# A change to a kernel

A Trainium2 kernel in raw Bass. Each change is traced through the code before it is run; then its result is given, and at the end why.

## The inputs

From the reference program:

~~~python
D_MODEL = 1024
BATCH = 1
SEQ = 512
DEPTH = 2
N_MIXERS = 2
D_FF = 2816
EPS = 1e-6
A_HEADS = 4
A_DK = 128
A_DV = 256
A_QK = A_HEADS * A_DK
A_V = A_HEADS * A_DV
A_CONV = 4
A_CHUNK = 64
A_PROJ = 2 * A_QK + 2 * A_V + 2 * A_HEADS
B_HEADS = 4
B_DH = 128
B_DV = 2 * B_DH
B_QK = B_HEADS * 2 * B_DH
B_V = B_HEADS * B_DV
B_PROJ = 2 * B_QK + B_V
ROPE_THETA = 500000.0
ROPE_DIM = B_DH // 4
Q_BLOCK = 128
N_A = (DEPTH + 1) // 2
N_B = DEPTH // 2
kernel_name = "hybrid_mlstm_diffattn_macaron_adaln"
_drawn_inputs = setup_inputs
def setup_inputs(seed: int = 0) -> dict:
    key = jax.random.key(seed)
    ks = jax.random.split(key, 24)
    f32 = jnp.float32
    def nrm(k, shape, scale):
        return jax.random.normal(k, shape, f32) * scale
    x = nrm(ks[0], (BATCH, SEQ, D_MODEL), 1.0)
    c = nrm(ks[1], (BATCH, D_MODEL), 1.0)
    offs = jax.random.randint(ks[2], (BATCH, 1), 0, 1024, dtype=jnp.int32)
    positions = (offs + jnp.arange(SEQ, dtype=jnp.int32)[None, :]).astype(jnp.int32)
    ada_w = nrm(ks[3], (DEPTH, D_MODEL, 9 * D_MODEL), 0.3 * D_MODEL ** -0.5)
    ada_base = jnp.zeros((DEPTH, 3, 3, D_MODEL), f32).at[:, :, 2, :].set(1.0)
    ada_b = (ada_base + nrm(ks[4], (DEPTH, 3, 3, D_MODEL), 0.02)).reshape(DEPTH, 9 * D_MODEL)
    norm_g = 1.0 + nrm(ks[5], (DEPTH, 3, D_MODEL), 0.02)
    ffn_w13 = nrm(ks[6], (DEPTH, 2, D_MODEL, 2 * D_FF), D_MODEL ** -0.5)
    ffn_w2 = nrm(ks[7], (DEPTH, 2, D_FF, D_MODEL), D_FF ** -0.5)
    a_w_in = nrm(ks[8], (N_A, D_MODEL, A_PROJ), D_MODEL ** -0.5)
    a_conv_w = nrm(ks[9], (N_A, A_CONV, 2 * A_QK), A_CONV ** -0.5)
    a_conv_b = nrm(ks[10], (N_A, 2 * A_QK), 0.02)
    i_bias = nrm(ks[11], (N_A, A_HEADS), 0.1)
    f_bias = jnp.linspace(3.0, 6.0, A_HEADS, dtype=f32)[None, :] + nrm(ks[12], (N_A, A_HEADS), 0.1)
    a_b_if = jnp.concatenate([i_bias, f_bias], axis=-1)
    a_norm_g = 1.0 + nrm(ks[13], (N_A, A_V), 0.02)
    a_w_out = nrm(ks[14], (N_A, A_V, D_MODEL), A_V ** -0.5)
    b_w_in = nrm(ks[15], (N_B, D_MODEL, B_PROJ), D_MODEL ** -0.5)
    b_lam = nrm(ks[16], (N_B, 4, B_DH), 0.1)
    b_norm_g = 1.0 + nrm(ks[17], (N_B, B_DV), 0.02)
    b_w_out = nrm(ks[18], (N_B, B_V, D_MODEL), B_V ** -0.5)
    final_g = 1.0 + nrm(ks[19], (D_MODEL,), 0.02)
    return {"x": x, "c": c, "positions": positions, "ada_w": ada_w, "ada_b": ada_b,
            "norm_g": norm_g, "ffn_w13": ffn_w13, "ffn_w2": ffn_w2,
            "a_w_in": a_w_in, "a_conv_w": a_conv_w, "a_conv_b": a_conv_b, "a_b_if": a_b_if,
            "a_norm_g": a_norm_g, "a_w_out": a_w_out,
            "b_w_in": b_w_in, "b_lam": b_lam, "b_norm_g": b_norm_g, "b_w_out": b_w_out,
            "final_g": final_g}
def setup_inputs(seed=0):
    import zlib
    import numpy as np
    out = dict(_drawn_inputs(seed))
    spreads = {}
    factors = {'a_conv_b': 8.0, 'a_norm_g': 12.773, 'b_norm_g': 23.937, 'final_g': 7.907}
    for name, (base, spread) in spreads.items():
        noise = np.random.default_rng([zlib.crc32(name.encode()), seed]).standard_normal(out[name].shape)
        drawn = base * np.exp(spread * noise) if base else spread * noise
        out[name] = __import__('jax').numpy.asarray(drawn.astype(out[name].dtype))
    for name, factor in factors.items():
        out[name] = (out[name] * factor).astype(out[name].dtype)
    return out
~~~

## The kernel

This version passes the check below. Parts that the changes do not touch are left out, as marked.

~~~python
import math
from contextlib import ExitStack
import numpy as np
import concourse.bass as bass
from concourse import mybir
F32 = mybir.dt.float32
F32R = mybir.dt.float32r
I32 = mybir.dt.int32
ALU = mybir.AluOpType
ACT = mybir.ActivationFunctionType
AX = mybir.AxisListType
P = 128
D = 1024
S = 512
FF = 2816
KT = D // P
FT = FF // P
ST = S // P
HEADS = 4
DK = 128
DV = 256
TAPS = 4
EPS = 1e-6
LAYERS = 2
SUBS = 3 * LAYERS
# ... lines 26 to 30 left out
SLOTS = 4
RAWS = 2
W2_SPLIT = (6, 6, 5, 5)
W2_START = (0, 6, 12, 17)
N13 = 2 * FT
# ... lines 36 to 44 stand in the diff
U_F1 = U_A + UNITS_A
U_F2 = U_F1 + UNITS[1]
U_B = U_F2 + UNITS[2]
U_F3 = U_B + UNITS_B
U_FFN = (U_F0, U_F1, U_F2, U_F3)
# ... lines 50 to 58 stand in the diff
T_A = more_uses(T_F0, *[PLAIN[0] // 2] * 4)
T_A_OUT = more_uses(T_A, 8, 8, 8, 8)
T_F1 = more_uses(T_A_OUT, 2, 2, 3, 3)
T_F2 = more_uses(T_F1, *[PLAIN[1] // 2] * 4)
T_B = more_uses(T_F2, *[PLAIN[2] // 2] * 4)
T_B_OUT = more_uses(T_B, 10, 10, 18, 18)
T_F3 = more_uses(T_B_OUT, 2, 2, 3, 3)
T_FFN = (T_F0, T_F1, T_F2, T_F3)
# ... lines 67 to 75 left out
N_FFN = (0, 2, 3, 5)
WHOLE_FIRST = 3
SQUARES = (KT + 1, KT + 4, KT + 1, KT + 1, KT + 4, KT + 1)
SQ_BASE = tuple(sum(SQUARES[:r]) for r in range(SUBS))
ADD_BASE = tuple(SQ_BASE[r] + r for r in range(SUBS))
Q_F0 = 0
Q_A = Q_F0 + KT
# ... lines 83 to 85 left out
Q_B = Q_F2 + 2 * KT
Q_B_OUT = Q_B + 2 * KT
Q_F3 = Q_B_OUT + KT
Q_RESULT = Q_F3 + 2 * KT
Q_IN = (Q_F0, Q_A, Q_F1, Q_F2, Q_B, Q_F3, Q_RESULT)
# ... lines 91 to 94 left out
SLICES = 9 * LAYERS
# ... lines 96 to 98 left out
LATE_SLICES = ((3, 9), (9, 14), (14, 18))
MOST = 6
COLS = {}
# ... lines 102 to 108 left out
def two_pi_parts(step):
    rest, parts = step * TWO_PI, []
    for _ in range(4):
        scale = 2.0 ** (10 - math.floor(math.log2(rest)))
        part = math.floor(rest * scale) / scale
# ... lines 114 to 116 left out
def build_trunk(nc, x_rows, x_cols, c_row, cols, gate_bias, rope_rows, positions, ada, w13, w2, wa, wb, out):
    ctx = ExitStack()
    with ctx:
        def sem(name):
            return ctx.enter_context(nc.semaphore(name))
# ... lines 122 to 124 left out
        def place(name, shape, dt=F32):
            offset = top[0]
            top[0] += (int(np.prod(shape[1:])) * 4 + 31) // 32 * 32
            return at(name, shape, dt, offset)
        x_home = top[0]
        x = place("x", [P, KT, S])
        h_hi = place("h_hi", [P, KT, S], F32R)
        h_lo = place("h_lo", [P, KT, S], F32R)
# ... lines 133 to 135 left out
        mod = at("mod", [P, KT, S], F32, arena_home + 8192)
        w_hi = [place(f"w_hi{i}", [P, 1024], F32R) for i in range(SLOTS)]
        w_lo = [place(f"w_lo{i}", [P, 1024], F32R) for i in range(SLOTS)]
# ... lines 139 to 152 left out
        region_end = top[0]
        col = place("col", [P, N_COLS])
        ada_v = place("ada_v", [P, SLICES, KT])
# ... lines 156 to 174 left out
        rope_row = place("rope_row", [ROPE_DIM, 2])
        lam_mul = place("lam_mul", [P, 2])
# ... lines 177 to 182 stand in the diff
        row_inv = place("row_inv", [P, 2, 2])
        bg_col = place("bg_col", [P, 2])
        zero = at("zero", [P, S], F32R, sq_home)
        assert top[0] <= nc.sbuf_usable_end, (top[0], nc.sbuf_usable_end)
        def carve(parts, start, end):
            made = []
            for name, shape in parts:
                made.append(at(name, shape, F32, start))
                start += int(np.prod(shape[1:])) * 4
            assert start <= end, (parts, start - end)
            return made
        early_ada, x_tok, raw2, raw3 = carve(
# ... lines 195 to 200 stand in the diff
                  (ada_region, ada_region + 4096))
        t_hi = [at(f"t_hi{i}", [P, KT // 2, H2], F32R, t_home[i][0]) for i in range(4)]
        t_lo = [at(f"t_lo{i}", [P, KT // 2, H2], F32R, t_home[i][1]) for i in range(4)]
        x_copy = nc.dram_tensor("x_copy", (P, KT, S), F32, kind="Internal").ap()
        a_qk, a_v, a_o, a_h, neg_m, exp_m, a_ws0, a_ws1 = carve(
            [("a_qk", [P, 8, S]), ("a_v", [P, ST, 1024]), ("a_o", [P, 8, S]), ("a_h", [P, 8, S]),
             ("neg_m", [P, HEADS, S]), ("exp_m", [P, HEADS, S]), ("a_ws0", [P, S - P]), ("a_ws1", [P, S - P])],
            region, region_end)
        a_ws = (a_ws0, a_ws1)
        rows = at("rows", [HEADS, 8, S], F32, region + 3 * 16384)
# ... lines 211 to 232 left out
        raw_loaded = [sem(f"raw_loaded{i}") for i in range(2 * RAWS)]
        hi_ready = sem("hi_ready")
        lo_ready = sem("lo_ready")
        unit_done = sem("unit_done")
# ... lines 237 to 240 left out
        sq_added = sem("sq_added")
# ... lines 242 to 248 left out
        src_ready = sem("src_ready")
        act_hi_ready = sem("act_hi_ready")
        act_lo_ready = sem("act_lo_ready")
        g_hi_ready = sem("g_hi_ready")
        g_lo_ready = sem("g_lo_ready")
# ... lines 254 to 259 stand in the diff
        tap_ready = sem("tap_ready")
        tap_done = sem("tap_done")
# ... lines 262 to 345 left out
        def right_sum(t):
            rows, half = ((0, 0), (0, 1), (1, 1), (1, 0))[t]
            return mod[:, rows * KT // 2:(rows + 1) * KT // 2, tok(half)]
# ... lines 349 to 352 left out
        def late_tiles(p, o, m):
            first, more = 6 * o, 1 if p == 0 else 0
# ... lines 355 to 368 left out
        def tok(half):
            return slice(half * H2, (half + 1) * H2)
# ... lines 371 to 377 left out
            return fast_banks(j)[0][:, :, 0:H2]
        def up_halves(j):
# ... lines 380 to 386 stand in the diff
        def slot(tile, r):
            return tile[:, :].rearrange("p (a s) -> p a s", a=2) if r < 3 else tile[:, 0:512]
        block = ctx.enter_context(nc.Block())
        @block.sync
        def _(sp):
            def load_unit(u, src, n=1024, after=None):
                base, more = u
                if 2 <= base < 4:
                    sp.dma_start(early_raw[base - 2][:, :], src).then_inc(early_raw_loaded[base - 2], 16)
                    return
                if base in (4, 5):
                    sp.wait_ge(lo_ready, base - 4 + 1)
                elif after is not None:
                    sp.wait_ge(lo_ready, after)
                elif base > 5:
                    sp.wait_ge(lo_ready, base + more - RAWS + 1)
                sp.dma_start(raw[base % RAWS][:, 0:n], src).then_inc(raw_loaded[base % RAWS], 16)
            def load_ada(sl, k):
                a = ada_place(sl, k)
                if a >= len(FAST_TILES):
                    sp.wait_ge(ada_used, a - 3)
                elif a >= 2:
                    sp.wait_ge(ada_used, a - 1)
                else:
                    sp.wait_ge(lo_ready, 4)
                sp.dma_start(ada_buffer(a), ada[sl * KT + k])\
                  .then_inc(ada_loaded[a % 4], 16)
            def load13(p, n, more=0):
                load_unit((U_FFN[p] + n, 4 * more), w13[p * N13 + n + 4 * more])
            def load2(p, m, o, more=0, after=None):
                n, k0 = W2_SPLIT[m] * P, W2_START[m] * P
                load_unit((W_FFN[p] + 4 * o + m, 4 * more), w2[p * KT + o + more][:, k0:k0 + n], n, after)
# ... lines 419 to 431 stand in the diff
                        sp.dma_start(raw[buffer], w13[p * N13 + 2 * (PLAIN[p] + j) + part])\
                          .then_inc(raw_loaded[buffer], 16)
                if p == 0:
                    for m in range(4, 2 * PLAIN[p]):
                        load13(p, m)
                        if m == 5:
                            load_ada(*FAST_TILES[0])
                            load_ada(*FAST_TILES[1])
# ... lines 440 to 452 stand in the diff
                            if n + 2 < len(FAST_TILES):
                                load_ada(*FAST_TILES[n + 2])
                for m in range(4):
                    load2(p, m, 0, after=W - 2 * FAST_SLOTS + 3 if m < RAWS else None)
                sp.wait_ge(unit_done, W)
                sp.dma_start(x[:, :, :], x_copy if p else x_cols).then_inc(x_loaded, 16)
                if p == 2:
                    sp.wait_ge(product_made, FAST_BEFORE[p] + FAST[p])
                    sp.dma_start(pos_i[:, :], positions.broadcast_to([ROPE_DIM, S])).then_inc(pos_loaded, 16)
# ... lines 462 to 471 left out
            for j in range(ST):
                sp.dma_start(x_tok[:, j, :], x_rows[:, j, :]).then_inc(x_tok_loaded[j], 16)
            sp.dma_start(col[:, :], cols).then_inc(col_loaded, 16)
# ... lines 475 to 482 left out
            sp.wait_ge(av_done, HEADS)
# ... lines 484 to 495 left out
            sp.wait_ge(stored, 16 * 6)
        @block.gpsimd
        def _(pool):
# ... lines 499 to 504 left out
            pool.affine_select(out=ident[:, :], in_=ident[:, :], compare_op=ALU.not_equal, fill=1.0,
                               base=0, pattern=[[-1, P]], channel_multiplier=1).then_inc(pool_consts, 1)
            pool.affine_select(out=mask_st[:, :], in_=mask_st[:, :], compare_op=ALU.is_ge, fill=MASKED,
                               base=0, pattern=[[1, P]], channel_multiplier=-1).then_inc(pool_consts, 1)
            pool.affine_select(out=mask_ts[:, :], in_=mask_ts[:, :], compare_op=ALU.is_ge, fill=MASKED,
                               base=0, pattern=[[-1, P]], channel_multiplier=1).then_inc(pool_consts, 1)
            def first_low(u):
                pool.wait_ge(hi_ready, u + 1)
# ... lines 513 to 522 left out
            def spread_row(n, row, dst, ready, loaded):
                pool.wait_ge(ready, 1)
                pool.dma_start(row_copy[n], rows[:, row, :]).then_inc(row_stored, 16)
                pool.wait_ge(row_stored, 16 * (n + 1))
# ... lines 527 to 539 stand in the diff
                pe.matmul(bank, a_hi, b_hi, start=start, stop=False, skip_group_check=onto)
                pe.matmul(bank, a_hi, b_lo, start=False, stop=False, skip_group_check=onto)
                return pe.matmul(bank, a_lo, b_hi, start=False, stop=stop, skip_group_check=onto)
            def block_of(s, n):
                return w_hi[s][:, n * P:(n + 1) * P], w_lo[s][:, n * P:(n + 1) * P]
# ... lines 545 to 547 left out
            def unit(base, more, bank):
                pe.wait_ge(lo_ready, base + more + 1)
# ... lines 550 to 552 left out
                last.then_inc(unit_done, 1)
            def first_group(U, T, n):
                def product(s, k, half):
                    t = tok(half)
                    last = three(acc[:, s, t], *block_of((U + s) % SLOTS, k),
                                 h_hi[:, k, t], h_lo[:, k, t], k == 0, k == KT - 1)
                    if half == 1 and k == KT - 1:
                        last.then_inc(unit_done, 1)
                for half in range(2):
                    together = 3 if half else 2
                    side_by_side = KT - 2 if half else KT
                    for k in range(side_by_side):
                        pe.wait_ge(act_lo_ready, Q_IN[n] + 8 * half + k + 1)
# ... lines 566 to 632 left out
            def opening_group():
                def product(s, k):
                    if k == 0:
                        pe.wait_ge(lo_ready, s + 1)
                        pe.wait_ge(x_kept_act, 2 + s // 2)
                    pe.wait_ge(act_lo_ready, k + 1)
                    last = three(acc[:, s, :], *block_of(s, k), h_hi[:, k, :], h_lo[:, k, :], k == 0, k == KT - 1)
                    if k == KT - 1:
                        last.then_inc(unit_done, 1)
# ... lines 642 to 667 left out
                pe.wait_ge(act_lo_ready, k + 1)
                for s in range(2):
                    pe.matmul(acc[:, s, :], block_of(s, k)[0], h_lo[:, k, :], start=False, stop=True)\
                      .then_inc(unit_done, 1)
                for s in range(2, 4):
                    product(s, k)
            def seven_products(p, j, more=0):
                B, F, T = U_FAST[p] + FAST_SLOTS * j, FAST_BEFORE[p], T_FFN[p]
                gate, up = fast_banks(j)
                first = 3 * (F + j) + 3 * more
                def lows(n):
                    pe.wait_ge(lo_ready, B + n + 1 + FAST_SLOTS * more)
                def term(bank, n, part, hi, lo, start):
                    s = (B + n) % SLOTS
                    for k in range(KT // 2):
                        c = slice(part * 512 + k * P, part * 512 + k * P + P)
                        last = three(bank, w_hi[s][:, c], w_lo[s][:, c], hi[:, k, :], lo[:, k, :],
                                     start and k == 0, k == KT // 2 - 1, onto=not start)
                    return last
                def block_of_h(rows, half):
                    k = slice(rows * KT // 2, (rows + 1) * KT // 2)
# ... lines 689 to 695 stand in the diff
                    for k in range(4):
                        pe.wait_ge(acc_free[k], T[k] + PLAIN[p] // 2)
                elif j:
                    pe.wait_ge(gate_made, F + j - 1 + more)
                    pe.wait_ge(product_made, F + j - 1 + more)
                if j < 2:
                    for bank in (gate[:, 0, 0:H2], up[:, 0, 0:H2]):
                        pe.matmul(bank, w_hi[B % SLOTS][:, 0:P], h_hi[:, 0, 0:H2], start=True, stop=True)
                term(gate[:, 1, 0:H2], 0, 0, *block_of_h(0, 0), True).then_inc(tap_ready, 1)
                term(up[:, 1, 0:H2], 0, 1, *factor(T3, 2), True).then_inc(unit_done, 1)
                lows(1)
                pe.wait_ge(tap_done, first + 1)
                term(gate[:, 1, 0:H2], 1, 1, *factor(T2, 3), False).then_inc(tap_ready, 1)
                term(gate[:, 0, 0:H2], 1, 0, *block_of_h(1, 0), False).then_inc(unit_done, 1)
                lows(2)
                pe.wait_ge(tap_done, first + 2)
                term(gate[:, 1, 0:H2], 2, 1, *factor(T1, 1), False).then_inc(tap_ready, 1)
                term(up[:, 0, 0:H2], 2, 0, *factor(T4, 4), False).then_inc(unit_done, 1)
                lows(3)
                pe.wait_ge(tap_done, first + 3)
                term(gate[:, 1, 0:H2], 3, 0, *block_of_h(1, 1), False).then_inc(unit_done, 1)
            def ffn(p):
                U, T, W = U_FFN[p], T_FFN[p], W_FFN[p]
# ... lines 719 to 731 left out
                def out_tile(j, bank, t, use, more=0, hold=False, between=lambda m: None):
                    pe.wait_ge(out_free[bank], O_FFN[p][bank] + 1 + use + more)
                    for m in range(4):
                        base = W + 4 * j + m
# ... lines 736 to 746 left out
                whole = slice(0, S)
# ... lines 748 to 778 left out
            def mixer_a():
                U, T = U_A, T_A
# ... lines 781 to 879 left out
                out_first_group(U + 25, T_A_OUT, Q_A_OUT,
                                {(2, 2): lambda: spread_inverse(2, aux[:, :]), (3, 0): last_sum, (4, 0): last_factor},
                                first=2)
                out_projection(U + 25, T_A_OUT, O_A_OUT, 2, early)
            def mixer_b():
                U, T = U_B, T_B
# ... lines 886 to 1006 left out
        def _(act):
            def high_part(base, more=0, n=1024):
                if 2 <= base < 4:
                    act.wait_ge(early_raw_loaded[base - 2], 16)
                elif base < 2:
                    act.wait_ge(raw_loaded[base], 16)
                else:
                    act.wait_ge(raw_loaded[base % RAWS], 16 * loads(base) + (16 // RAWS) * more)
                    act.wait_ge(unit_done, base + more - SLOTS + 1)
                src = early_raw[base - 2] if 2 <= base < 4 else raw[base % RAWS]
                act.activation(w_hi[base % SLOTS][:, 0:n], src[:, 0:n], ACT.Copy).then_inc(hi_ready, 1)
            def split_high(q, k, t=slice(0, S), bias=None, dst=None):
                act.wait_ge(src_ready, q + 1)
                if bias is None:
                    ins = act.activation(h_hi[:, k, t] if dst is None else dst, buf[k % 2][:, t], ACT.Copy)
                else:
                    ins = act.activation(h_hi[:, k, t], modulated_home(q, k)[:, t], ACT.Identity,
                                         bias=bias[:, k:k + 1])
# ... lines 1025 to 1047 left out
            def square(r, i, xs, t=slice(0, S), more=0):
                act.wait_ge(sq_added, ADD_BASE[r] + i + 1 + more)
                act.activation(sq[:, t], xs, ACT.Square).then_inc(sq_done, 1)
            def gate_of(p, f):
                u, j, F = U_FFN[p] + 2 * f, f % 2, FT * p + f
                act.wait_ge(unit_done, u + 1)
                if F >= 2:
                    act.wait_ge(g_lo_ready, F - 1)
                act.activation(buf[j][:, :], acc[:, 2 * j, :], ACT.Silu).then_inc(acc_free[2 * j], 1)
            def product_high(p, f):
                j = f % 2
                act.wait_ge(acc_free[2 * j + 1], T_FFN[p][2 * j + 1] + f // 2 + 1)
# ... lines 1060 to 1070 stand in the diff
                    if p and t in (T1, T2):
                        act.wait_ge(x_stored, 32 * p)
                    act.activation(t_hi[t][:, :, :], right_sum(t), ACT.Copy, scale=-1.0 if t == T2 else 1.0)\
                       .then_inc(t_hi_ready, 1)
                def factor_high(j, n):
                    if j == FAST[p]:
                        high_part(W + n, 0, W2_SPLIT[n] * P)
# ... lines 1078 to 1084 stand in the diff
                    act.wait_ge(tap_ready, 3 * (F + j) + n + 1)
                    act.activation(dst, gate[:, 1, 0:H2], ACT.Copy).then_inc(tap_done, 1)
                def keep_shared(j):
                    act.wait_ge(unit_done, B + FAST_SLOTS * j + 1)
                    if j >= 2:
                        act.wait_ge(product_made, F + j - 1)
                    act.activation(shared[j % 2][:, :], fast_banks(j)[1][:, 1, 0:H2], ACT.Copy).then_inc(shared_kept, 1)
                def fast_gate(j):
                    act.wait_ge(unit_done, B + FAST_SLOTS * (j + 1))
                    act.wait_ge(g_lo_ready, FT * p + PLAIN[p] + j - 1)
                    act.activation(buf[j % 2][:, :].rearrange("p (a s) -> p a s", a=2), gate_halves(j), ACT.Silu)\
                       .then_inc(gate_made, 1)
# ... lines 1097 to 1121 stand in the diff
                        gate_of(p, c + 3)
                    tap(j, 0)
                    factor_high(j, 3)
                    tap(j, 1)
                    factor_high(j + 1, 0)
# ... lines 1127 to 1134 left out
                if p == 1:
                    act.wait_ge(c_loaded, 32)
                    act.activation(cond[:, :], cond[:, :], ACT.Silu).then_inc(cond_ready, 1)
# ... lines 1138 to 1185 left out
            def mixer_a():
                U, T = U_A, T_A
# ... lines 1188 to 1201 left out
                def decays(h):
# ... lines 1203 to 1205 left out
                    for j in range(ST):
                        u = u_col[:, 4 * j + h:4 * j + h + 1]
                        o = WT_OFF[j]
                        ins = act.activation(a_wt[h % 2][:, o:o + P], buf[h % 2][:, j * P:(j + 1) * P],
                                             ACT.Exp, bias=u)
                        if j < ST - 1:
                            ins = act.activation(a_wt[h % 2][:, o + P:o + S - j * P],
# ... lines 1213 to 1279 left out
            def mixer_b():
                U, T = U_B, T_B
# ... lines 1282 to 1304 left out
                def exps(n):
# ... lines 1306 to 1310 left out
                    for c in range(2):
                        act.activation(b_p[n % 2][:, c, 0:(i + 1) * P], acc[:, 2 + c, 0:(i + 1) * P], ACT.Exp,
                                       bias=neg_max[:, n % 2, c:c + 1], accum_out=row_sum[:, n % 2, c:c + 1])\
# ... lines 1314 to 1389 left out
            def pool_shift(k):
# ... lines 1391 to 1396 left out
                act.activation(ada_v[:, 0, k:k + 1], early_sum[:, 0, k:k + 1], ACT.Identity,
                               bias=col[:, COLS["ada_b"] + k:COLS["ada_b"] + k + 1]).then_inc(shift_summed, 1)
# ... lines 1399 to 1445 left out
        def _(dve):
# ... lines 1447 to 1453 left out
            def low_part(base, more=0, n=1024):
                dve.wait_ge(hi_ready, base + more + 1)
                s = base % SLOTS
                dve.tensor_tensor(w_lo[s][:, 0:n], raw[base % RAWS][:, 0:n],
                                  w_hi[s][:, 0:n].bitcast(F32), ALU.subtract).then_inc(lo_ready, 1)
            def lows(q, bias, make, t=slice(0, S)):
                def low(k):
                    dve.wait_ge(act_hi_ready, q + k + 1)
                    hi = h_hi[:, k, t].bitcast(F32)
                    if bias is None:
                        ins = dve.tensor_tensor(h_lo[:, k, t], buf[k % 2][:, t], hi, ALU.subtract)
                    else:
                        ins = dve.scalar_tensor_tensor(out=h_lo[:, k, t], in0=modulated_home(q, k)[:, t],
                                                       scalar=bias[:, k:k + 1], in1=hi,
                                                       op0=ALU.add, op1=ALU.subtract)
                    ins.then_inc(act_lo_ready, 1)
                for k in range(KT + 1):
                    if k < KT:
                        if k >= homes(q):
                            dve.wait_ge(act_lo_ready, q + k - homes(q) + 1)
# ... lines 1474 to 1476 left out
            def inverse_rms(n, half):
                dve.wait_ge(std_ready, 2 * n + half + 1)
                dve.reciprocal(rstd[:, tok(half)], rstd[:, tok(half)]).then_inc(rstd_ready, 1)
            def norm(n, U, update=None, add=None, mixer=False):
                dve.wait_ge(ada_ready, 3 * n + 2 - EARLY)
# ... lines 1482 to 1487 stand in the diff
                    if k == 3:
                        update(4)
                    if k == 4:
                        low_part(U + 1)
                        add(4)
# ... lines 1493 to 1497 left out
                    if k == 7:
                        add(6)
                        update(7)
                def modulated(k, half):
                    if k == 0:
                        dve.wait_ge(rstd_ready, 2 * n + half + 1)
                    if mixer and half == 0:
# ... lines 1505 to 1510 stand in the diff
                inverse_rms(n, 0)
                if not mixer:
                    low_part(U)
                dve.wait_ge(scale_ready, n)
                lows(Q_IN[n], ada_v[:, 3 * n, :], lambda k: modulated(k, 0), tok(0))
                low_part(U + 2)
# ... lines 1517 to 1524 left out
            def prepare_residual(r, factor):
# ... lines 1526 to 1528 left out
                dve.memset(sumsq[:, :], 0.0).then_inc(sq_added, 1)
# ... lines 1530 to 1564 left out
            def late_biases(p):
                first, last = LATE_SLICES[p]
                n = last - first
                dve.wait_ge(ada_used, (last - EARLY) * KT)
                dve.wait_ge(ada_ready, first - EARLY)
# ... lines 1570 to 1572 left out
            def product(p, f):
                j, F = f % 2, FT * p + f
                dve.wait_ge(unit_done, U_FFN[p] + 2 * f + 2)
                dve.wait_ge(acc_free[2 * j], T_FFN[p][2 * j] + f // 2 + 1)
                dve.tensor_tensor(buf[j][:, :], buf[j][:, :], acc[:, 2 * j + 1, :], ALU.mult)\
                   .then_inc(acc_free[2 * j + 1], 1)
            def product_low(p, f):
                dve.wait_ge(g_hi_ready, FT * p + f + 1)
                dve.tensor_tensor(g_lo[:, f, :], buf[f % 2][:, :], g_hi[:, f, :].bitcast(F32), ALU.subtract)\
                   .then_inc(g_lo_ready, 1)
            def fast_pairs(p):
                B, W, F, c = U_FAST[p], W_FFN[p], FAST_BEFORE[p], PLAIN[p] - 4
                U = U_FFN[p] + 2 * c
                def right_sum_of(i):
# ... lines 1587 to 1598 stand in the diff
                    hi = t_hi[t][:, :, :].bitcast(F32)
                    if t == T2:
                        ins = dve.scalar_tensor_tensor(out=t_lo[t][:, :, :], in0=right_sum(t), scalar=-1.0, in1=hi,
                                                       op0=ALU.mult, op1=ALU.subtract)
                    else:
# ... lines 1604 to 1617 stand in the diff
                        else:
                            dve.wait_ge(t_lo_ready, 4 * (p + 1))
                        dve.tensor_tensor(arena[:, 8:10, :], arena[:, 2 * up + 1:2 * up + 3, :],
                                          arena[:, 2 * up:2 * up + 1, :].broadcast_to([P, 2, 512]), ALU.add)\
                           .then_inc(sums_ready, 1)
                    else:
                        dve.wait_ge(sums_ready, done + n)
                        if n == 2 and j:
                            dve.wait_ge(lo_ready, B + FAST_SLOTS * j)
                        a, b = ((8, 2 * gate), (10, 2 * gate + 1))[n - 1]
                        dve.tensor_tensor(arena[:, 9 + n, :], arena[:, a, :], arena[:, b, :], ALU.add)\
                           .then_inc(sums_ready, 1)
                def factor_low(j, n):
                    if j == FAST[p]:
                        low_part(W + n, 0, W2_SPLIT[n] * P)
# ... lines 1633 to 1639 stand in the diff
                    dve.wait_ge(tap_done, 3 * (F + j + 1))
                    dve.wait_ge(shared_kept, F + j + 1)
                    up, y = up_halves(j), buf[j % 2][:, :].rearrange("p (a s) -> p a s", a=2)
                    dve.tensor_tensor(up[:, 0:4:3, :], up[:, 0:4:3, :],
                                      shared[j % 2][:, :].unsqueeze(1).broadcast_to([P, 2, H2]), ALU.add)\
                       .then_inc(up_added, 1)
                    dve.wait_ge(up_added, F + j + 1)
# ... lines 1647 to 1672 stand in the diff
                    if j:
                        fast_product(j - 1)
                    else:
                        product(p, c + 3)
                    left_sum(j + 1, 1)
                    left_sum(j + 1, 2)
# ... lines 1679 to 1691 left out
            def ffn(p):
# ... lines 1693 to 1702 left out
                dve.wait_ge(unit_done, W_FFN[p])
                dve.wait_ge(x_loaded, 16 * (p + 1))
                prepare_residual(r, 0.5)
                W = W_FFN[p]
# ... lines 1707 to 1769 left out
            def mixer_a():
                U, T = U_A, T_A
# ... lines 1772 to 1777 left out
                for t in range(8):
# ... lines 1779 to 1782 left out
                    tap = [colv("conv_w", TAPS * t + j) for j in range(TAPS)]
                    link(dve.tensor_scalar(y[:, :], p, tap[3], colv("conv_b", t), ALU.mult, ALU.add))
                    for back in range(1, TAPS):
                        ins = dve.scalar_tensor_tensor(out=y[:, back:S], in0=p[:, 0:S - back],
# ... lines 1787 to 1834 left out
                def weights(h):
# ... lines 1836 to 1842 left out
                    for j in range(1, ST):
# ... lines 1844 to 1848 left out
                        ins = dve.tensor_tensor(a_ws[h % 2][:, n:], w,
# ... lines 1850 to 1962 left out
            def trig_reduce(step):
                A, B = trig_a[:, :], trig_b[:, :]
# ... lines 1965 to 1977 left out
            def mixer_b():
                U, T = U_B, T_B
# ... lines 1980 to 2252 left out
~~~

## The check

Each version is built for the chip and then run in the instruction-level simulator with its race detector on. The run must end, and the outputs must be finite and agree with the reference within bounds. A version can fail by a data race, a semaphore race, a deadlock, NaN or inf, wrong values, a read of memory that it has not written, or a refusal by the build. The simulator fills memory that was never written with NaN and refuses most reads of bytes that still belong to an earlier tile. The race detector takes semaphore waits and drains, with what follows from them, as order. Queue order serves between TensorE's matmuls and transposes, except in the row-tile case below; on another engine it does not order a compute instruction's write after an earlier compute instruction's read, whatever the distance. It also counts as data races, when nothing orders them, two engines on one PSUM bank and 32-partition quadrant, reads included; two matmuls from different row tiles of one tiling mode into one bank and quadrant; and two Pool instructions in which different Q7 cores both read or both write the same 16 partitions, the cores being counted from each operand's start partition. A wait on an engine's compute instruction covers its earlier compute instructions. Most reads of SBUF or PSUM bytes last written under another tensor's name are refused, padding included.

## Change 1, to the kernel above

~~~diff
--- before.py
+++ after.py
@@ -36,9 +36,11 @@
 NW2 = 4 * KT
 UNITS_A = 8 + 1 + 8 + 8 + 8
 UNITS_B = 16 + 8 + 8
-PLAIN = (4, 4, 4, 4)
+PLAIN = (4, 2, 2, 2)
 FAST = tuple(FT - n for n in PLAIN)
 FAST_SLOTS = 4
+SOON = 2
+PAIR_LOADS = tuple((n - (SOON if p else 0)) // 2 for p, n in enumerate(FAST))
 UNITS = tuple(2 * n + FAST_SLOTS * m + NW2 for n, m in zip(PLAIN, FAST))
 U_F0 = 0
 U_A = U_F0 + UNITS[0]
@@ -50,9 +52,9 @@
 U_FAST = tuple(u + 2 * n for u, n in zip(U_FFN, PLAIN))
 W_FFN = tuple(u + FAST_SLOTS * m for u, m in zip(U_FAST, FAST))
 FAST_BEFORE = tuple(sum(FAST[:p]) for p in range(4))
-HALF_BEFORE = tuple(n // 2 for n in FAST_BEFORE)
+HALF_BEFORE = tuple(sum(PAIR_LOADS[:p]) for p in range(4))
 def loads(base):
-    return base // RAWS - sum(FAST_SLOTS * FAST[p] // RAWS - FAST[p] // 2 for p in range(4) if base >= W_FFN[p])
+    return base // RAWS - sum(FAST_SLOTS * FAST[p] // RAWS - PAIR_LOADS[p] for p in range(4) if base >= W_FFN[p])
 def more_uses(before, *uses):
     return tuple(b + u for b, u in zip(before, uses))
 T_F0 = (0, 0, 0, 0)
@@ -177,6 +179,7 @@
         lam_exp = place("lam_exp", [P, 2])
         neg_lam = place("neg_lam", [P, 1])
         u_col = place("u_col", [P, ST * HEADS])
+        shift_gap = place("shift_gap", [P, KT // 2])
         neg_max = place("neg_max", [P, 2, 2])
         row_max = place("row_max", [P, 2, 2])
         row_sum = place("row_sum", [P, 2, 2])
@@ -195,6 +198,7 @@
             [("early_ada", [P, KT, EARLY, 1024]), ("x_tok", [P, ST, D]), ("raw2", [P, 1024]), ("raw3", [P, 1024])],
             region, region_end)
         early_raw = (raw2, raw3)
+        soon, = carve([("soon", [P, SOON, 8, 512])], region_end - SOON * 16384, region_end)
         ada_early = carve([("ada_early0", [P, 1024]), ("ada_early1", [P, 1024])], region_end - 8192, region_end)
         T1, T3, T2, T4 = range(4)
         t_home = ((x_home + 8192, x_home + 12288), (sq_home, sq_home + 4096), (x_home, x_home + 4096),
@@ -254,6 +258,8 @@
         full_ready = sem("full_ready")
         whole_ready = sem("whole_ready")
         t_summed = sem("t_summed")
+        gap_ready = sem("gap_ready")
+        soon_loaded = sem("soon_loaded")
         t_hi_ready = sem("t_hi_ready")
         t_lo_ready = sem("t_lo_ready")
         sums_ready = sem("sums_ready")
@@ -380,7 +386,10 @@
             return fast_banks(j)[1][:, :, :].rearrange("p a (b s) -> p (a b) s", b=2)
         def fast_raw(j):
             return (1, 0) if j % 2 == 0 else (3, 2)
-        def two_factors(j, r):
+        def two_factors(p, j, r):
+            if p and j < SOON:
+                a, b = ((2, 5), (3, 6), (1, 4), (7, 7))[r]
+                return soon[:, j, a:b + 1:b - a, :] if a < b else soon[:, j, 7, :]
             gate, up = fast_raw(j)
             a, b = ((2 * gate, 9), (2 * gate + 1, 10), (2 * up + 1, 8), (11, 11))[r]
             return arena[:, a:b + 1:b - a, :] if a < b else arena[:, 11, :]
@@ -419,13 +428,22 @@
             def ffn_fast(p):
                 B, W, n = U_FAST[p], W_FFN[p], N_FFN[p]
                 def store_x(half):
-                    sp.wait_ge(src_ready, Q_IN[n] + KT * (half + 1))
+                    if half:
+                        sp.wait_ge(sq_added, ADD_BASE[n - 1] + 1 + SQUARES[n - 1])
+                    else:
+                        sp.wait_ge(src_ready, Q_IN[n] + KT)
                     sp.dma_start(x_copy[:, :, tok(half)], x[:, :, tok(half)]).then_inc(x_stored, 16)
+                def load_soon(j):
+                    sp.wait_ge(unit_done, U_FFN[p])
+                    for part, first in enumerate((2, 0)):
+                        sp.dma_start(soon[:, j, first:first + 2, :].rearrange("p a s -> p (a s)"),
+                                     w13[p * N13 + 2 * (PLAIN[p] + j) + part]).then_inc(soon_loaded, 16)
                 def load_pair(j):
+                    first = SOON if p else 0
                     for part, buffer in enumerate(fast_raw(j)):
-                        if j == 0:
+                        if j == first:
                             sp.wait_ge(lo_ready, B - (B - 1 - buffer) % RAWS)
-                        elif j == 1:
+                        elif j == first + 1:
                             sp.wait_ge(t_lo_ready, 4 * (p + 1))
                         else:
                             sp.wait_ge(lo_ready, B + FAST_SLOTS * (j - 2) + 3)
@@ -440,13 +458,11 @@
                 else:
                     for i in range(4):
                         load13(p, i)
+                    load_soon(0)
                     store_x(0)
-                    load13(p, 4)
-                    load13(p, 5)
+                    load_soon(1)
                     store_x(1)
-                    load13(p, 6)
-                    load13(p, 7)
-                for j in range(FAST[p]):
+                for j in range(SOON if p else 0, FAST[p]):
                     load_pair(j)
                     if p == 0:
                         for n in beside_pair(j - 2):
@@ -527,13 +543,30 @@
                 pool.dma_start(dst[:, :, :], row_copy[n].unsqueeze(0).broadcast_to([P, HEADS, S])).then_inc(loaded, 16)
             spread_row(0, 4, neg_m, m_rows_ready, neg_m_loaded)
             spread_row(1, 6, exp_m, em_row_ready, exp_m_loaded)
-            def whole(p, k):
-                pool.wait_ge(act_lo_ready, Q_IN[N_FFN[p]] + 2 * KT)
-                pool.tensor_tensor(mod[:, k, :], h_hi[:, k, :].bitcast(F32), h_lo[:, k, :].bitcast(F32), ALU.add)\
-                    .then_inc(whole_ready, 1)
+            def whole_block(p):
+                rows = slice(KT // 2, KT)
+                pool.wait_ge(act_lo_ready, Q_IN[N_FFN[p]] + KT)
+                pool.tensor_tensor(mod[:, rows, tok(0)], h_hi[:, rows, tok(0)].bitcast(F32),
+                                   h_lo[:, rows, tok(0)].bitcast(F32), ALU.add).then_inc(whole_ready, 1)
+            def soon_sums(p, j):
+                done = 3 * (FAST_BEFORE[p] + j)
+                pool.wait_ge(soon_loaded, 32 * (SOON * (p - 1) + j + 1))
+                pool.tensor_tensor(soon[:, j, 4, :], soon[:, j, 1, :], soon[:, j, 0, :], ALU.add)
+                pool.tensor_tensor(soon[:, j, 5, :], soon[:, j, 2, :], soon[:, j, 0, :], ALU.add).then_inc(sums_ready, 1)
+                pool.wait_ge(sums_ready, done + 1)
+                for n in (1, 2):
+                    pool.wait_ge(sums_ready, done + n)
+                    pool.tensor_tensor(soon[:, j, 5 + n, :], soon[:, j, (4, 6)[n - 1], :], soon[:, j, 1 + n, :], ALU.add)\
+                        .then_inc(sums_ready, 1)
+            def last_right_sum(p):
+                pool.wait_ge(t_summed, 4 * p + 3)
+                pool.wait_ge(whole_ready, p)
+                pool.tensor_tensor(right_sum(T4), right_sum(T2), right_sum(T4), ALU.subtract).then_inc(t_summed, 1)
             for p in range(1, 4):
-                for k in range(KT // 2, KT):
-                    whole(p, k)
+                whole_block(p)
+                for j in range(SOON):
+                    soon_sums(p, j)
+                last_right_sum(p)
         @block.tensor
         def _(pe):
             def three(bank, a_hi, a_lo, b_hi, b_lo, start, stop, onto=False):
@@ -689,7 +722,7 @@
                     return h_hi[:, k, tok(half)], h_lo[:, k, tok(half)]
                 def factor(t, n):
                     if j == 0:
-                        pe.wait_ge(t_lo_ready, 4 * p + n)
+                        pe.wait_ge(t_lo_ready, 4 * p + ((T3, T2, T1, T4).index(t) + 1 if p else n))
                     return t_hi[t], t_lo[t]
                 lows(0)
                 if j == 1:
@@ -1060,11 +1093,6 @@
                 act.activation(g_hi[:, f, :], buf[j][:, :], ACT.Copy).then_inc(g_hi_ready, 1)
             def fast_pairs(p):
                 B, W, F, c = U_FAST[p], W_FFN[p], FAST_BEFORE[p], PLAIN[p] - 4
-                def full_modulated(ks):
-                    for k in ks:
-                        act.wait_ge(act_lo_ready, Q_IN[N_FFN[p]] + KT + k + 1)
-                        act.activation(mod[:, k, :], mod[:, k, :], ACT.Identity,
-                                       bias=ada_v[:, 3 * N_FFN[p], k:k + 1]).then_inc(full_ready, 1)
                 def right_high(i):
                     t = (T1, T3, T2, T4)[i]
                     act.wait_ge(t_summed, 4 * p + i + 1)
@@ -1078,7 +1106,7 @@
                         return
                     act.wait_ge(sums_ready, 3 * (F + j) + (1, 2, 1, 3)[n])
                     act.wait_ge(unit_done, B + FAST_SLOTS * j + n - SLOTS + 1)
-                    act.activation(slot(w_hi[(B + n) % SLOTS], n), two_factors(j, n), ACT.Copy).then_inc(hi_ready, 1)
+                    act.activation(slot(w_hi[(B + n) % SLOTS], n), two_factors(p, j, n), ACT.Copy).then_inc(hi_ready, 1)
                 def tap(j, n):
                     gate, up = fast_banks(j)
                     dst = (gate[:, 0, 0:H2], up[:, 0, 0:H2], up[:, 1, H2:S])[n]
@@ -1097,25 +1125,49 @@
                 def fast_high(j):
                     act.wait_ge(product_made, F + j + 1)
                     act.activation(g_hi[:, PLAIN[p] + j, :], buf[j % 2][:, :], ACT.Copy).then_inc(g_hi_ready, 1)
-                U = U_FFN[p] + 2 * c
-                high_part(U + 4)
-                gate_of(p, c)
-                high_part(U + 5)
-                product_high(p, c)
+                def plain_then_fast():
+                    U = U_FFN[p] + 2 * c
+                    high_part(U + 4)
+                    gate_of(p, c)
+                    high_part(U + 5)
+                    product_high(p, c)
+                    gate_of(p, c + 1)
+                    high_part(U + 6)
+                    product_high(p, c + 1)
+                    high_part(U + 7)
+                    for i in range(4):
+                        right_high(i)
+                    gate_of(p, c + 2)
+                    for n in range(2):
+                        factor_high(0, n)
+                    product_high(p, c + 2)
+                    factor_high(0, 2)
+                def fast_soon():
+                    right_high(0)
+                    act.preload_act_table(ACT.Silu)
+                    factor_high(0, 0)
+                    right_high(1)
+                    right_high(2)
+                    factor_high(0, 1)
+                    gate_of(p, 0)
+                    factor_high(0, 2)
+                    tap(0, 0)
+                    right_high(3)
+                    factor_high(0, 3)
+                    gate_of(p, 1)
+                    tap(0, 1)
+                    factor_high(1, 0)
+                    factor_high(1, 1)
+                    tap(0, 2)
+                    keep_shared(0)
+                    product_high(p, 0)
+                    product_high(p, 1)
+                    factor_high(1, 2)
                 if p:
-                    full_modulated(range(KT // 2))
-                gate_of(p, c + 1)
-                high_part(U + 6)
-                product_high(p, c + 1)
-                high_part(U + 7)
-                for i in range(4):
-                    right_high(i)
-                gate_of(p, c + 2)
-                for n in range(2):
-                    factor_high(0, n)
-                product_high(p, c + 2)
-                factor_high(0, 2)
-                for j in range(FAST[p]):
+                    fast_soon()
+                else:
+                    plain_then_fast()
+                for j in range(1 if p else 0, FAST[p]):
                     if j:
                         fast_gate(j - 1)
                     else:
@@ -1482,6 +1534,9 @@
                 dve.scalar_tensor_tensor(out=scale_col[:, :], in0=ada_v[:, 3 * n + 1, :], scalar=1.0,
                                          in1=colv("norm_g", n * KT, KT), op0=ALU.add, op1=ALU.mult)\
                    .then_inc(scale_ready, 1)
+                if n in N_FFN:
+                    dve.tensor_tensor(shift_gap[:, :], ada_v[:, 3 * n, KT // 2:KT], ada_v[:, 3 * n, 0:KT // 2],
+                                      ALU.subtract).then_inc(gap_ready, 1)
                 def between(k):
                     if k == 2:
                         low_part(U)
@@ -1505,6 +1560,10 @@
                         between(k)
                     if k == 1 and half == 0 and not mixer:
                         low_part(U + 1)
+                    if n in N_FFN and half and k == KT // 2 + 1:
+                        dve.wait_ge(src_ready, Q_IN[n] + KT + KT // 2)
+                        dve.tensor_tensor(right_sum(T1), right_sum(T1), right_sum(T3), ALU.subtract)\
+                           .then_inc(t_summed, 1)
                     dve.scalar_tensor_tensor(out=modulated_home(Q_IN[n], k)[:, tok(half)], in0=x[:, k, tok(half)],
                                              scalar=scale_col[:, k:k + 1], in1=rstd[:, tok(half)],
                                              op0=ALU.mult, op1=ALU.mult).then_inc(src_ready, 1)
@@ -1587,12 +1646,27 @@
                     b11, b12, b22, b21 = (right_sum(t) for t in (T1, T3, T2, T4))
                     dst, one, other, op = ((b11, b11, b12, ALU.subtract), (b12, b22, b12, ALU.subtract),
                                            (b22, b22, b11, ALU.add), (b21, b22, b21, ALU.subtract))[i]
-                    dve.wait_ge(full_ready, KT + KT // 2 * p)
-                    if i and p:
-                        dve.wait_ge(whole_ready, KT // 2 * p)
+                    dve.wait_ge(full_ready, KT)
                     if i:
-                        dve.wait_ge(t_summed, 4 * p + i)
+                        dve.wait_ge(t_summed, i)
                     dve.tensor_tensor(dst, one, other, op).then_inc(t_summed, 1)
+                def right_sums_soon():
+                    shift = ada_v[:, 3 * N_FFN[p], :]
+                    dve.wait_ge(act_lo_ready, Q_IN[N_FFN[p]] + 2 * KT)
+                    dve.wait_ge(t_summed, 4 * p + 1)
+                    dve.wait_ge(gap_ready, p)
+                    for k in range(KT // 2):
+                        ins = dve.scalar_tensor_tensor(out=mod[:, k, tok(1)], in0=mod[:, KT // 2 + k, tok(1)],
+                                                       scalar=shift_gap[:, k:k + 1], in1=mod[:, k, tok(1)],
+                                                       op0=ALU.add, op1=ALU.subtract)
+                    ins.then_inc(t_summed, 1)
+                    dve.wait_ge(t_summed, 4 * p + 2)
+                    for k in range(KT // 2):
+                        row = KT // 2 + k
+                        ins = dve.scalar_tensor_tensor(out=mod[:, row, tok(1)], in0=mod[:, row, tok(1)],
+                                                       scalar=shift[:, row:row + 1], in1=mod[:, k, tok(0)],
+                                                       op0=ALU.add, op1=ALU.add)
+                    ins.then_inc(t_summed, 1)
                 def right_low(i):
                     t = (T1, T3, T2, T4)[i]
                     dve.wait_ge(t_hi_ready, 4 * p + i + 1)
@@ -1604,14 +1678,14 @@
                         ins = dve.tensor_tensor(t_lo[t][:, :, :], right_sum(t), hi, ALU.subtract)
                     ins.then_inc(t_lo_ready, 1)
                 def left_sum(j, n):
-                    if j == FAST[p]:
+                    if j == FAST[p] or p and j < SOON:
                         return
                     gate, up = fast_raw(j)
                     done = 3 * (F + j)
                     if n == 0:
                         for part, buffer in enumerate((gate, up)):
                             count = loads(B + (B - buffer) % RAWS) if buffer < RAWS else HALF_BEFORE[p] + 1
-                            count += j // 2
+                            count += (j - (SOON if p else 0)) // 2
                             dve.wait_ge(raw_loaded[buffer], 16 * count)
                         if j:
                             dve.wait_ge(lo_ready, B + FAST_SLOTS * (j - 1) + 3)
@@ -1633,7 +1707,7 @@
                         return
                     dve.wait_ge(hi_ready, B + FAST_SLOTS * j + n + 1)
                     s = (B + n) % SLOTS
-                    dve.tensor_tensor(slot(w_lo[s], n), two_factors(j, n), slot(w_hi[s], n).bitcast(F32), ALU.subtract)\
+                    dve.tensor_tensor(slot(w_lo[s], n), two_factors(p, j, n), slot(w_hi[s], n).bitcast(F32), ALU.subtract)\
                        .then_inc(lo_ready, 1)
                 def fast_product(j):
                     dve.wait_ge(unit_done, B + FAST_SLOTS * j + 3)
@@ -1647,26 +1721,47 @@
                     dve.wait_ge(gate_made, F + j + 1)
                     dve.scalar_tensor_tensor(out=y, in0=up[:, 0:4:3, :], scalar=-1.0, in1=y, op0=ALU.mult, op1=ALU.mult)\
                        .then_inc(product_made, 1)
-                low_part(U + 4)
-                product(p, c)
-                low_part(U + 5)
-                product_low(p, c)
-                right_sum_of(0)
-                product(p, c + 1)
-                low_part(U + 6)
-                product_low(p, c + 1)
-                for i in range(1, 4):
-                    right_sum_of(i)
-                low_part(U + 7)
-                for i in range(4):
-                    right_low(i)
-                for n in range(3):
-                    left_sum(0, n)
-                product(p, c + 2)
-                factor_low(0, 0)
-                factor_low(0, 1)
-                product_low(p, c + 2)
-                for j in range(FAST[p]):
+                def plain_then_fast():
+                    low_part(U + 4)
+                    product(p, c)
+                    low_part(U + 5)
+                    product_low(p, c)
+                    right_sum_of(0)
+                    product(p, c + 1)
+                    low_part(U + 6)
+                    product_low(p, c + 1)
+                    for i in range(1, 4):
+                        right_sum_of(i)
+                    low_part(U + 7)
+                    for i in range(4):
+                        right_low(i)
+                    for n in range(3):
+                        left_sum(0, n)
+                    product(p, c + 2)
+                    factor_low(0, 0)
+                    factor_low(0, 1)
+                    product_low(p, c + 2)
+                def fast_soon():
+                    right_sums_soon()
+                    factor_low(0, 0)
+                    right_low(1)
+                    right_low(2)
+                    factor_low(0, 1)
+                    right_low(0)
+                    factor_low(0, 2)
+                    product(p, 0)
+                    right_low(3)
+                    factor_low(0, 3)
+                    product(p, 1)
+                    factor_low(1, 0)
+                    product_low(p, 0)
+                    factor_low(1, 1)
+                    product_low(p, 1)
+                if p:
+                    fast_soon()
+                else:
+                    plain_then_fast()
+                for j in range(1 if p else 0, FAST[p]):
                     factor_low(j, 2)
                     factor_low(j, 3)
                     left_sum(j + 1, 0)
~~~

### Trace

1. Hunks in order.
- Constants: `PLAIN` to (4,2,2,2), `SOON`, `PAIR_LOADS`; `HALF_BEFORE` and `loads` follow.
- SBUF: `shift_gap` [P,4]; `soon` [P,2,8,512], the last 32768 bytes of the region.
- Semaphores `gap_ready`, `soon_loaded`; `two_factors` takes p.
- SP: `store_x(1)` waits on `sq_added`; `load_soon` is added; `load_pair` starts at j=2 for p>0.
- Pool: `whole_block`, `soon_sums`, `last_right_sum` replace `whole`.
- PE: the `t_lo_ready` index.
- ACT and DVE: `full_modulated` goes, `fast_soon` is added; `norm` makes `shift_gap` and T1; `right_sums_soon`; `left_sum` counts.

2. Counts. FAST becomes (18,20,20,20) and PAIR_LOADS (9,9,9,9). For p=1, j=2..19 is 18 pairs, nine on `fast_raw` (1,0) and nine on (3,2), so each buffer gets nine loads. `loads` subtracts 40-9=31 per later layer, which leaves nine. For j=2 and j=3 `(j - 2) // 2` is 0, and raw2 and raw3 ask for `HALF_BEFORE[p] + 1`, the first new load. U_F1 = 112+33 = 145 and B = 149: buffer 0 waits for lo_ready 149, buffer 1 for 148, the last units on them. The counts agree.

3. Left factors from `soon`. Part 0 (gate) goes to rows 2,3 and part 1 (up) to 0,1. The sums are 4=1+0, 5=2+0, 6=4+2, 7=6+3. The old code with gate=1, up=0 gives arena 8=1+0, 9=2+0, 10=8+2, 11=10+3. The pairs (2,5),(3,6),(1,4),7 correspond. Each j adds three to `sums_ready`; the unsignalled first Pool add is covered by the second. Could the DVE's j=2 increments meet a Pool j=1 target? `left_sum(2, 0)` comes after `factor_low(1, 3)`, whose hi_ready follows an ACT wait for `3 * (F + j) + 3`. Not possible.

4. Right factors. T1 = b11-b12, the shift of rows 0..3 cancelling. T3 adds `shift_gap` (upper minus lower shift) to b22-b12; T2 adds the upper shift to b22 and T1; T4 is T2 minus b21, which Pool formed from h_hi+h_lo with the shift in it. These are the old sums. t_summed reaches 4p+1 in `norm`, +2 and +3 in `right_sums_soon`, +4 on Pool. The algebra needs unbiased rows in `mod`; the body of `modulated_home` is left out.

5. In-place T1 at half 1, k=5. Does ACT still read `mod` rows 0..3 of half 0? `low` waits `act_hi_ready` for every k of half 0 first, so those reads are over. Rows 0..3 of half 1 are written, by `src_ready` Q_IN+12. Pool's write to rows 4..7 of half 0 waits act_lo_ready Q_IN+8, after both readers. The scalar operands are [P,1] fp32 columns, and every Pool operand is SBUF.

6. `store_x(1)` no longer waits for all DVE reads of x. Does t_hi[T1] overwrite x rows 4..7 too early? t_summed 4p+1 alone would not cover modulated(5..7, half 1). ACT's `split_high` waits `src_ready` q+1 per row, and the last half-1 row of that norm belongs before `right_high(0)` on the ACT queue; its call is in left-out lines. x itself is final: ADD_BASE+1+SQUARES is the last squares addition of the residual, after each x update.

7. `t_lo` order. DVE runs right_low 1,2,0,3, that is T3,T2,T1,T4; the PE index uses that same order. ACT makes T1,T3,T2,T4 and `right_low(i)` waits i+1. Both are consistent.

8. Deadlock trial, p=1. ACT factor_high(0,0) needs unit_done B-3 = U+1 and Pool's first sum. DVE's three sums need no factors. gate_of(0), factor 2, then tap(0,0) need PE's h block and slot 0; right_high(3) follows Pool. DVE product(0) follows gate_of(0), and right_low(3) follows right_high(3). factor_high(1,1) needs unit_done B+2, which needs only lows(1), tap 0, T2. factor_high(1,2) needs B+3, after tap(0,1) and T4. No cycle appears. `preload_act_table` is not described by the Trainium skill.

9. Memory of `soon`. The SP waits unit_done U_FFN[p], so the earlier sublayer's products are done. Its rows are DMA-written or Pool-written under the name `soon` before any read. The layout of g_hi and g_lo is left out. `left_sum(2, 0)` overwrites arena 8..9, which is mod rows 4,5, after lo_ready B+7, which covers `right_low(3)`; that in turn waited for ACT. This closes.

10. Loading of `soon`. Each `load_soon` issues two DMAs, each `.then_inc(soon_loaded, 16)`: 32 for j=0, 32 for j=1. Pool waits `32 * (SOON * (p - 1) + j + 1)`: for p=1, 32 then 64. Can j=1's increments arrive before j=0's have all landed? Between the two calls SP executes only `store_x(0)`, with a wait on `src_ready` Q_IN+8 from DVE, and issues a store. The second `load_soon` waits `unit_done` U_FFN[p], already met. Nothing on SP waits for soon_loaded 32, and Pool's j=0 sums feed neither `src_ready` nor this first wait.

11. All four loads can therefore be in flight on one semaphore. The Trainium skill's DMA page says each participating engine posts its own +1, that engines finish independently, that completion is not FIFO per issuing engine, and that two in-flight DMAs sharing a semaphore can satisfy an intermediate threshold early. The value 32 can be, for example, 20 increments from j=0 and 12 from j=1, so Pool may add unlanded rows. The threshold 64 (a total) is sound; 32 is not. For p=2 the thresholds 96 and 128 repeat it: 96 is intermediate again.

12. Contrast: x_stored is waited at 32p, a complete total; `x_tok_loaded[j]` gives each load in flight its own semaphore; `raw_loaded` has one per buffer, reloaded only after consumption. Nothing of that kind stands between load_soon(0) and load_soon(1).

13. Ranking. Arithmetic, counts and the visible handshakes hold. The one open fault is the intermediate wait on `soon_loaded`, which increments of different DMAs can meet, first at p=1, j=0. The same gap leaves Pool's read of `soon` unordered after its DMA, but the ambiguous wait comes first. The forecast is a semaphore race.

Verdict before the run: it fails with a semaphore race (chance of passing: 14 in 100).

### Result

The version failed with a semaphore race.

~~~text
SemaphoreRace: Pool (I-1203) waits for semaphore $132 soon_loaded >= 32, which can be met by SP (I-506) (incremented it to 16), SP (I-507) (incremented it to 32) and also by SP (I-511) (incremented it to 48), SP (I-512) (incremented it to 64): on hardware the wait may pass after either.
~~~

## Trying a fix

Step 11 found this fault: Pool I-1203 wants `soon_loaded` >= 32 from SP I-506 and I-507, the j=0 loads, yet I-511 and I-512, the j=1 loads, can fill that count. One semaphore per j makes each wait, 32p, a complete total without delaying the second load.

~~~diff
--- before.py
+++ after.py
@@ -260,5 +260,5 @@
         t_summed = sem("t_summed")
         gap_ready = sem("gap_ready")
-        soon_loaded = sem("soon_loaded")
+        soon_loaded = [sem(f"soon_loaded{j}") for j in range(SOON)]
         t_hi_ready = sem("t_hi_ready")
         t_lo_ready = sem("t_lo_ready")
@@ -438,5 +438,5 @@
                     for part, first in enumerate((2, 0)):
                         sp.dma_start(soon[:, j, first:first + 2, :].rearrange("p a s -> p (a s)"),
-                                     w13[p * N13 + 2 * (PLAIN[p] + j) + part]).then_inc(soon_loaded, 16)
+                                     w13[p * N13 + 2 * (PLAIN[p] + j) + part]).then_inc(soon_loaded[j], 16)
                 def load_pair(j):
                     first = SOON if p else 0
@@ -551,5 +551,5 @@
             def soon_sums(p, j):
                 done = 3 * (FAST_BEFORE[p] + j)
-                pool.wait_ge(soon_loaded, 32 * (SOON * (p - 1) + j + 1))
+                pool.wait_ge(soon_loaded[j], 32 * p)
                 pool.tensor_tensor(soon[:, j, 4, :], soon[:, j, 1, :], soon[:, j, 0, :], ALU.add)
                 pool.tensor_tensor(soon[:, j, 5, :], soon[:, j, 2, :], soon[:, j, 0, :], ALU.add).then_inc(sums_ready, 1)
~~~

Each semaphore gains 32 per sublayer from two DMAs, so 32, 64 and 96 need every increment issued so far. The next sublayer's loads follow `unit_done`, which follows Pool's sums and therefore its wait. One more semaphore is needed, and the printed index 132 leaves room unless many follow. The main risk is a second fault hidden behind this one, in the left-out layout beneath `soon` or in the new right sums; the visible handshakes hold, so passing is likelier. Chance of passing: 76 in 100.

The patched version passed the check.

The run confirms the cause and the patch, which was not run on a chip. The patch cures the fault: each `soon_loaded[j]` counts only its own slot's loads, and `32 * p` is their full total. It adds no wait, so `load_soon(1)` can still be issued before the j=0 loads land; the price is one more semaphore. The passing check reports nothing from the left-out layout that the forecast named as a risk.

## Why change 1 failed

Where a wait counts DMA increments, as here, an increment that it did not count is safe only when it is ordered after that wait or after the increments that the wait counted; the j=1 loads were ordered after neither. The rule is the check's, and the Trainium skill's DMA page gives its hardware ground.

Before the change these left-hand rows came through `raw`, with one `raw_loaded` per buffer and a wait before each reload.

The kernel could also go wrong on a chip (not run): Pool's sums could take unlanded rows of `soon`, and the DMA page reports stale data from this pattern in one test program on trn2.

The trace in hindsight. The forecast was right, and by the real cause. Steps 10 and 11 decided it, and they hold.

One detail of step 6 is wrong by the printed code: `t_home` puts `t_hi[T1]` at `x_home + 8192` and `t_lo[T1]` at `x_home + 12288`, so with x rows of 2048 bytes `t_hi[T1]` covers x rows 4 and 5 and `t_lo[T1]` starts at row 6. The forecast did not rest on it.

Step 4 rested on the left-out body of `modulated_home`, and step 6 on the left-out calls of `split_high`; step 8 left `preload_act_table` open, and step 9 the layout of `g_hi` and `g_lo`. The failing run settles none of these. The patched version keeps those lines unchanged, so the check found no fault in them; that says nothing about the chip. The trace named no second fault beyond the same gap's unordered read, which the repair also removes.

To carry over. When a change adds loads for several buffers on one DMA semaphore, check for each intermediate wait whether a later load can be issued before the earlier ones are known to have landed; one semaphore per buffer in flight makes each wait a full total.
